# A change to a kernel

A Trainium2 kernel in Tile for eight cores. Each change is traced through the code before it is run; then its result is given, and at the end why.

## The inputs

From the reference program:

~~~python
D_MODEL = 1024
BATCH = 1
SEQ = 1024
DEPTH = 1
HEAD_DIM = 64
ATT_WIDTH = D_MODEL
CONV_WIDTH = D_MODEL
MIX_WIDTH = ATT_WIDTH + CONV_WIDTH
N_Q_HEADS = ATT_WIDTH // HEAD_DIM
N_KV_HEADS = 4
Q_PER_KV = N_Q_HEADS // N_KV_HEADS
KV_WIDTH = N_KV_HEADS * HEAD_DIM
N_CONV_GROUPS = CONV_WIDTH // HEAD_DIM
CONV_K = 31
DILATED_PATTERNS = ((128, 1), (512, 4), (2048, 16))
BLK = 128
NORM_EPS = 1e-6
LN_EPS = 1e-5
SPLIT_SIZES = (ATT_WIDTH, KV_WIDTH, KV_WIDTH, ATT_WIDTH, CONV_WIDTH, CONV_WIDTH, CONV_WIDTH)
IN_COLS = sum(SPLIT_SIZES)
kernel_name = "hybrid_dilated_attn_conformer_conv"
_drawn_inputs = setup_float32
def setup_float32(seed: int = 0) -> dict:
    key = jax.random.key(0)
    ks = jax.random.split(key, 9)
    f32 = jnp.float32
    x = jax.random.normal(ks[0], (BATCH, SEQ, D_MODEL), f32)
    norm_g = 1.0 + 0.02 * jax.random.normal(ks[1], (DEPTH, D_MODEL), f32)
    w_in = jax.random.normal(ks[2], (DEPTH, D_MODEL, IN_COLS), f32) * D_MODEL ** -0.5
    conv_w = jax.random.normal(ks[3], (DEPTH, CONV_K, CONV_WIDTH), f32) * CONV_K ** -0.5
    conv_b = 0.02 * jax.random.normal(ks[4], (DEPTH, CONV_WIDTH), f32)
    conv_ln_g = 1.0 + 0.02 * jax.random.normal(ks[5], (DEPTH, CONV_WIDTH), f32)
    conv_ln_b = 0.02 * jax.random.normal(ks[6], (DEPTH, CONV_WIDTH), f32)
    w_out = jax.random.normal(ks[7], (DEPTH, MIX_WIDTH, D_MODEL), f32) * MIX_WIDTH ** -0.5
    final_norm_g = 1.0 + 0.02 * jax.random.normal(ks[8], (D_MODEL,), f32)
    return {"x": x, "norm_g": norm_g, "w_in": w_in, "conv_w": conv_w, "conv_b": conv_b,
            "conv_ln_g": conv_ln_g, "conv_ln_b": conv_ln_b, "w_out": w_out,
            "final_norm_g": final_norm_g}
def setup_float32(seed=0):
    import zlib
    import numpy as np
    out = dict(_drawn_inputs(seed))
    spreads = {}
    factors = {'norm_g': 5.797,
     'conv_b': 5.997,
     'conv_ln_g': 8.0,
     'conv_ln_b': 8.0,
     'final_norm_g': 3.001}
    for name, (base, spread) in spreads.items():
        noise = np.random.default_rng([zlib.crc32(name.encode()), seed]).standard_normal(out[name].shape)
        drawn = base * np.exp(spread * noise) if base else spread * noise
        out[name] = __import__('jax').numpy.asarray(drawn.astype(out[name].dtype))
    for name, factor in factors.items():
        out[name] = (out[name] * factor).astype(out[name].dtype)
    return out
def setup_inputs():
    return {k: jnp.asarray(v).astype(jnp.bfloat16) for k, v in setup_float32(0).items()}
~~~

## The kernel

This version passes the check below.

~~~python
import math
import ml_dtypes
import numpy as np
import concourse.tile as tile
from concourse import bass, mybir
from concourse.libnrt import PhysicalAddress, get_dma_mask_from_physical, logical_to_physical_core_id
G = [list(range(8))]
BF, F32 = mybir.dt.bfloat16, mybir.dt.float32
ALU = mybir.AluOpType
ACT = mybir.ActivationFunctionType
ET = mybir.EngineType
S, D = 1024, 1024
PAD = 28
def input_shard_spec():
    return {}
def _bf(a):
    return np.asarray(a, np.float32).astype(ml_dtypes.bfloat16)
def _split3(a):
    out, rest = [], np.asarray(a, np.float64)
    for _ in range(3):
        h = _bf(rest).astype(np.float64)
        out.append(h)
        rest = rest - h
    return out
LN2_HI = float(_bf(math.log(2.0)))
ONE_W, TWO_W = -LN2_HI, math.log(2.0) - LN2_HI
def _tables():
    p = np.arange(128)[:, None]
    ident = np.eye(128)
    c = np.arange(256)[None, :]
    nat = np.where((c >= p) & (c <= p + 128), 0.0, -1e30)
    e = 128 + p - c
    res = np.where((e >= 0) & ((e <= 128) | (e % 4 == 0)), 0.0, -1e30)
    q = np.arange(256)[None, :]
    natT = np.where((q >= p) & (q <= p + 128), ONE_W, -1e30)
    eT = q - p
    cnt = np.where(eT >= 0, (eT <= 128).astype(float) + (eT % 4 == 0), 0.0)
    resT = np.where(cnt > 1, TWO_W, np.where(cnt > 0, ONE_W, -1e30))
    i32 = np.concatenate([0.5 * np.eye(32)] * 4, axis=0)
    sel = np.zeros((128, 4, 8))
    for s in range(4):
        for tg in range(8):
            k = 4 * tg + s - 1
            if k >= 0:
                sel[k, s, tg] = 1.0
    perm = np.zeros((128, 4, 128))
    for cc in range(4):
        for pp in range(128):
            perm[32 * cc + pp // 4, cc, pp] = 1.0
    rsel = np.where((np.arange(4)[None, :] == p % 4), 0.0, -1e30)
    oh = np.zeros((128, 4, 32))
    sb_ = np.zeros((128, 4, 128))
    for s in range(4):
        oh[:, s, s % 2::2] = 2.0
        sb_[64 * (s // 2) + s % 2, s, 0:64] = 1.0
        sb_[64 * (s // 2) + 32 + s % 2, s, 64:128] = 1.0
    pair = (p % 64 == np.arange(128)[None, :] % 64).astype(float)
    return _bf(np.concatenate([ident, c - p - 128.0, nat, res, natT, natT[:, :128], resT, i32, sel.reshape(128, 32), perm.reshape(128, 512), rsel, oh.reshape(128, 128), sb_.reshape(128, 512), pair], axis=1))
T_ID, T_REL, T_NAT, T_RES, T_NATT, T_REST, T_I32, T_SEL, T_PERM, T_RSEL, T_OH, T_SB, T_PAIR, T_END = np.cumsum([0, 128, 256, 256, 256, 384, 256, 32, 32, 512, 4, 128, 512, 128]).tolist()
def _slope(head):
    return float(np.float32(2.0 ** (-8.0 * (head + 1) / 16)))
def _slopes():
    return np.asarray([[f * _slope(2 * core + h) for f in (1.0, 4.0) for h in range(2)] for core in range(8)], np.float32)
def _qrows():
    out = np.zeros((8, 33, 2, S), np.float64)
    i = np.arange(S)
    for core in range(8):
        for h in range(2):
            slope = _slope(2 * core + h)
            s3 = _split3(slope)
            for n in range(3):
                out[core, n, h] = s3[n]
                out[core, 3 + n, h] = s3[n]
            for n, t in enumerate(_split3(-slope * i)):
                out[core, 6 + n, h] = t
    return _bf(out)
def _krows():
    out = np.zeros((33, S), np.float64)
    j = np.arange(S)
    out[0:3] = j // 4 * 4
    out[3:6] = j % 4
    out[6:9] = 1.0
    out[32] = 1.0
    return _bf(out)
def _masks(arm):
    base = arm.logical - arm.logical % 8
    me = arm.pa.phys
    phys = [logical_to_physical_core_id(base + r, arm.node_id_4, trn_type="TRN2") for r in range(8)]
    return arm.logical % 8, phys, [get_dma_mask_from_physical(me, p) for p in phys]
def kernel(tc: tile.TileContext, ins: dict, outs: list) -> None:
    nc = tc.nc
    out = outs[0]
    x, w_in, w_out = ins["x"], ins["w_in"][0], ins["w_out"][0]
    pe, act, dve, pool = nc.tensor, nc.scalar, nc.vector, nc.gpsimd
    tab_d = nc.inline_tensor(_tables(), name="tab_d")
    q_d = nc.inline_tensor(_qrows(), name="q_d")
    s_d = nc.inline_tensor(_slopes(), name="s_d")
    k_d = nc.inline_tensor(_krows(), name="k_d")
    with (
        tc.sbuf_pool(name="sb", bufs=1) as sb,
        tc.psum_pool(name="ring", bufs=6) as ring,
        tc.psum_pool(name="op", bufs=2) as opool,
        tc.manual_schedule(),
    ):
        def st(shape, dt, name):
            return sb.tile(shape, dt, name=name)
        def ps(name="ps"):
            return ring.tile([128, 512], F32, name=name, tag="ring")
        pid = nc.sync.partition_id()
        xr = st([128, D], BF, "xr")
        pid_a = nc.gpsimd.partition_id()
        nc.sync.dma_start(out=xr[0:64, :], in_=x[0][bass.ds(pid * 64, 64), :])
        nc.gpsimd.dma_start(out=xr[64:128, :], in_=x[0][bass.ds(512 + pid_a * 64, 64), :])
        half = st([128, 1], F32, "half")
        dve.memset(half[:], -0.5)
        warm = st([128, 1], F32, "warm")
        act.activation(warm[:], half[:], ACT.Exp)
        tab = st([128, T_END], BF, "tab")
        nc.scalar.dma_start(out=tab[:, 0:T_NATT], in_=tab_d[:, 0:T_NATT])
        w_kv = st([128, 8, 512], BF, "w_kv")
        kv_src = w_in[:, 1024:1536].rearrange("(k p) c -> p k c", p=128)
        nc.scalar.dma_start(out=w_kv[:, 0:1, :], in_=kv_src[:, 0:1, :])
        ng = st([8, 128], BF, "ng")
        nc.scalar.dma_start(out=ng[:], in_=ins["norm_g"][0].rearrange("(k p) -> k p", p=128))
        vec = st([128, 128], BF, "vec")
        dve.memset(vec[:], 0.0)
        nc.sync.dma_start(out=w_kv[:, 1:8, :], in_=kv_src[:, 1:8, :])
        def wtile(name):
            return st([128, 8, 128], BF, name)
        def wload(t, off, k0=0, k1=8):
            src = w_in.rearrange("(k p) c -> p k c", p=128)
            nc.sync.dma_start(out=t[:, k0:k1, :], in_=src[:, k0:k1, bass.ds(off, 128)])
        w_q, w_glu, w_val, w_cg, w_g = [wtile(n) for n in ("w_q", "w_glu", "w_val", "w_cg", "w_g")]
        wload(w_q, pid * 128)
        wload(w_glu, 3584 + pid * 128, 0, 2)
        qa = st([128, S], BF, "qa")
        qb = st([128, S], BF, "qb")
        kt = st([128, S], BF, "kt")
        ident = tab[:, T_ID:T_REL]
        ones_f = st([128, 128], F32, "ones_f")
        pool.memset(ones_f[:], 1.0)
        ones_m = st([128, 128], BF, "ones_m")
        pool.memset(ones_m[:], 1.0 / D)
        zz = st([128, 512], BF, "zz")
        dve.memset(zz[:], 0.0)
        wps_ = ps("pewarm")
        def pewarm(n):
            for _ in range(n):
                pe.matmul(wps_[:], lhsT=zz[:, 0:128], rhs=zz[:], start=True, stop=True)
        pewarm(8)
        hs = st([128, 4, S + PAD], BF, "hs")
        pool.memset(hs[:, :, 0:PAD + 3], 0.0)
        hT = [st([128, 8, 2, 128], BF, f"hT{i}") for i in range(4)]
        kvr = st([128, 8, 128], BF, "kvr")
        with tc.collective(replica_groups=G, shared_outs=[t[:] for t in hT] + [kvr[:]], sems=5) as cc:
            sq = st([128, D], F32, "sq")
            ssq = st([128, 2], F32, "ssq")
            act.activation(sq[:, 0:512], xr[:, 0:512], ACT.Square, accum_out=ssq[:, 0:1])
            dve.tensor_tensor_reduce(out=sq[:, 512:1024], in0=xr[:, 512:1024], in1=xr[:, 512:1024], scale=1.0, scalar=D * 1e-6, op0=ALU.mult, op1=ALU.add, accum_out=ssq[:, 1:2])
            rs = st([128, 1], F32, "rs")
            dve.tensor_tensor(out=rs[:], in0=ssq[:, 0:1], in1=ssq[:, 1:2], op=ALU.add)
            pool.tensor_tensor(out=rs[:], in0=rs[:], in1=half[:], op=ALU.pow)
            vps = ps("vps")
            pe.matmul(vps[:, 0:8], lhsT=ng[:], rhs=ident[0:8, 0:8], start=True, stop=True)
            tps = ring.tile([128, 8, 128], BF, name="tps", tag="ring")
            for k in range(8):
                pe.transpose(tps[:, k, :], xr[:, k * 128:(k + 1) * 128], ident)
            pewarm(5)
            vT = st([128, 25], F32, "vT")
            act.copy(vT[:, 0:8], vps[:, 0:8])
            gx = st([128, 8, 128], F32, "gx")
            def gmul(i):
                ks = slice(i * 4, i * 4 + 4)
                dve.tensor_tensor(out=gx[:, ks, :], in0=tps[:, ks, :], in1=vT[:, ks].unsqueeze(2).to_broadcast([128, 4, 128]), op=ALU.mult)
            gmul(0)
            dg0 = st([128, 128], F32, "dg0")
            dve.tensor_scalar(out=dg0[:], in0=ident, scalar1=rs[:], scalar2=math.sqrt(D), op0=ALU.mult, op1=ALU.mult)
            gmul(1)
            pool.tensor_copy(out=w_glu[0:1, 2, 0:1], in_=gx[0:1, 4, 0:1])
            wload(w_glu, 3584 + pid * 128, 2, 8)
            sl = st([128, 4], F32, "sl")
            nc.sync.dma_start(out=sl[:], in_=s_d[bass.ds(pid, 1), :].to_broadcast([128, 4]))
            nc.sync.dma_start(out=vec[24:25, :], in_=ins["conv_b"][:, bass.ds(pid * 128, 128)])
            nc.sync.dma_start(out=vec[8:16, :], in_=ins["conv_ln_g"][0].rearrange("(k p) -> k p", p=128))
            nc.sync.dma_start(out=vec[16:24, :], in_=ins["conv_ln_b"][0].rearrange("(k p) -> k p", p=128))
            rb0 = ps("rb0")
            pe.matmul(rb0[:, 0:128], lhsT=ones_f[:], rhs=dg0[:], start=True, stop=True)
            pewarm(4)
            xt = st([128, 8, 128], BF, "xt")
            for c in range(4):
                ks = slice(c * 2, c * 2 + 2)
                dve.tensor_tensor(out=xt[:, ks, :], in0=gx[:, ks, :], in1=rb0[:, 0:128].unsqueeze(1).to_broadcast([128, 2, 128]), op=ALU.mult)
            for c in range(4):
                inc = cc.remote_dma_broadcast_einops(hT[c][:], xt[:, c * 2:c * 2 + 2, :], remote_sem=cc.sems[c], repeat="R p k t -> S p R k t")
            kvp = [ps("kvp") for _ in range(2)]
            for k in range(8):
                for g in range(4):
                    for a in range(2):
                        c0 = 256 * a + 64 * g
                        pe.matmul(kvp[g // 2][64 * a:64 * a + 64, (g % 2) * 128:(g % 2) * 128 + 128], lhsT=w_kv[:, k, c0:c0 + 64], rhs=xt[:, k, :], start=(k == 0 and g % 2 == 0), stop=(k == 7 and g % 2 == 1), tile_position=(0, 64 * a), skip_group_check=True)
            kvs = st([128, 8, 128], BF, "kvs")
            def twice(i):
                return dict(out=kvs[:, 4 * i:4 * i + 4, :].rearrange("p (g d) t -> p g d t", d=2), in_=kvp[i][:, 0:256].rearrange("p (g t) -> p g t", g=2).unsqueeze(2).to_broadcast([128, 2, 2, 128]))
            act.copy(**twice(0))
            dve.tensor_copy(**twice(1))
            inc2 = cc.remote_dma_broadcast_einops(kvr[:], kvs[:], remote_sem=cc.sems[4], rearrange="R p S t -> S p R t")
            pool.tensor_copy(out=tab[0:1, T_I32:T_I32 + 1], in_=kvs[0:1, 0, 0:1])
            for c in range(4):
                cc.wait_inc(cc.sems[c], inc, acquire=[hT[c][:]])
            cc.wait_inc(cc.sems[4], inc2, acquire=[kvr[:]])
        nc.sync.dma_start(out=tab[:, T_I32:T_END], in_=tab_d[:, T_I32:T_END])
        cw = st([31, 128], BF, "cw")
        nc.sync.dma_start(out=cw[:], in_=ins["conv_w"][0][:, bass.ds(pid * 128, 128)])
        wload(w_val, 2560 + pid * 128)
        nc.sync.dma_start(out=tab[:, T_NATT:T_I32], in_=tab_d[:, T_NATT:T_I32])
        nc.sync.dma_start(out=kt[64:97, :], in_=k_d[:])
        nc.sync.dma_start(out=qa[64:97, :], in_=q_d[bass.ds(pid, 1), :, 0, :].rearrange("o r s -> (o r) s"))
        nc.sync.dma_start(out=qb[64:97, :], in_=q_d[bass.ds(pid, 1), :, 1, :].rearrange("o r s -> (o r) s"))
        wload(w_cg, 4608 + pid * 128)
        wload(w_g, 1536 + pid * 128)
        wo = st([128, 16, D], BF, "wo")
        wo_src = w_out.rearrange("(k p) c -> p k c", p=128)
        for k in (8, 12):
            nc.sync.dma_start(out=wo[:, k:k + 4, :], in_=wo_src[:, k:k + 4, :])
        def mm(p, w, k, n):
            pe.matmul(p[:], lhsT=w[:, k, :], rhs=hT[k // 2][:, :, k % 2, n * 64:(n + 1) * 64], start=(k == 0), stop=(k == 7))
        def project(w, n, name, p=None):
            p = ps(name) if p is None else p
            for k in range(8):
                mm(p, w, k, n)
            return p
        p4 = [(w_q, n, ps("p_q")) for n in range(2)] + [(w_glu, n, opool.tile([128, 512], F32, name="p_glu", tag="o")) for n in range(2)]
        for c in range(4):
            for w, n, p in p4:
                for k in (2 * c, 2 * c + 1):
                    mm(p, w, k, n)
        k2 = st([128, S], BF, "k2")
        q2 = st([128, S], BF, "q2")
        bias = st([128, 4, 256], F32, "bias")
        for i in range(4):
            at = T_NAT if i < 2 else T_RES
            dve.scalar_tensor_tensor(out=bias[:, i, :], in0=tab[:, T_REL:T_NAT], scalar=sl[:, i:i + 1], in1=tab[:, at:at + 256], op0=ALU.mult, op1=ALU.add)
        def bytok(t, n):
            return t[:, n * 512:n * 512 + 512].rearrange("p (r t) -> p r t", r=8)
        for n in range(2):
            dve.tensor_copy(out=bytok(k2[64:128, :], n), in_=kvr[0:64, :, n * 64:n * 64 + 64])
        def kq(n):
            cs = slice(n * 512, (n + 1) * 512)
            act.copy(bytok(kt[0:64, :], n), kvr[0:64, :, n * 64:n * 64 + 64])
            act.mul(qa[0:64, cs], p4[n][2][0:64, :], 0.125)
            act.mul(q2[64:128, cs], p4[n][2][64:128, :], 0.125)
        vt = st([128, S], BF, "vt")
        for n in range(2):
            pool.tensor_copy(out=bytok(vt[64:128, :], n), in_=kvr[64:128, :, n * 64:n * 64 + 64])
        qs = [qa, qb]
        scr = st([128, 256], BF, "scr")
        m1 = [st([128, 2, 4], F32, f"m1{h}") for h in range(2)]
        m2 = [st([128, 2, 4], F32, f"m2{h}") for h in range(2)]
        def smax(p, o, n, which, dst):
            dve.tensor_tensor_reduce(out=scr[:, 0:n], in0=p[:, o:o + n], in1=bias[:, which, 256 - n:256], scale=1.0, scalar=-3e38, op0=ALU.add, op1=ALU.max, accum_out=dst)
        def scores(h, tiles):
            wide = 128 * (h + 1)
            per = 512 // wide
            for t in tiles:
                todo = []
                if t < 2:
                    for i in range(2):
                        b = 4 * h + 2 * t + i
                        lo = max(0, b - 1) * 128
                        n = (b + 1) * 128 - lo
                        todo.append((i * 256, n, slice(b * 128, (b + 1) * 128), slice(lo, lo + n), 0, m1[h], 2 * t + i))
                else:
                    for i in range(per):
                        r = (t - 2) * per + i
                        todo.append((i * wide, wide, bass.ds(r + 512 * h, 128, 4), bass.ds(r, wide, 4), 2, m2[h], r))
                pp = [ps("s") for _ in range(2)]
                for o, n, qc, kc, w, m, col in todo:
                    pe.matmul(pp[0][:, o:o + n], lhsT=qa[0:64, qc], rhs=kt[0:64, kc], start=True, stop=True, tile_position=(0, 0))
                    pe.matmul(pp[1][:, o:o + n], lhsT=q2[64:128, qc], rhs=k2[64:128, kc], start=True, stop=True, tile_position=(64, 0))
                for a in range(2):
                    for o, n, qc, kc, w, m, col in todo:
                        smax(pp[a], o, n, w + a, m[:, a, col:col + 1])
        def permute(h):
            m2b = st([128, 8], BF, f"m2b{h}")
            dve.tensor_copy(out=m2b[:], in_=m2[h][:].rearrange("p a r -> p (a r)"))
            return m2b
        def permute2(h, m2b):
            pp = ps("perm")
            for c in range(4):
                pe.matmul(pp[:, c * 8:c * 8 + 8], lhsT=tab[:, T_PERM + c * 128:T_PERM + (c + 1) * 128], rhs=m2b[:], start=True, stop=True)
            t1 = st([128, 8, 4], F32, f"t1{h}")
            dve.tensor_tensor(out=t1[:], in0=pp[:, 0:32].rearrange("p (c r) -> p c r", r=4), in1=tab[:, T_RSEL:T_OH].unsqueeze(1).to_broadcast([128, 8, 4]), op=ALU.add)
            t2 = st([128, 4, 2], F32, f"t2{h}")
            dve.tensor_reduce(out=t2[:].rearrange("p c a -> p (c a)"), in_=t1[:], axis=mybir.AxisListType.X, op=ALU.max)
            t3 = st([128, 4, 2], F32, f"t3{h}")
            dve.tensor_tensor(out=t3[:], in0=t2[:], in1=m1[h][:].rearrange("p a c -> p c a"), op=ALU.max)
            mb = st([128, 8], BF, f"mb{h}")
            dve.tensor_scalar(out=mb[:], in0=t3[:].rearrange("p c a -> p (c a)"), scalar1=-1.0, scalar2=None, op0=ALU.mult)
            return mb
        def mrow(h, mb):
            cs = slice(h * 512, h * 512 + 512)
            for a in range(2):
                mr = ps("mrow")
                for c in range(4):
                    pe.matmul(mr[96:97, c * 128:(c + 1) * 128], lhsT=mb[:, 2 * c + a:2 * c + a + 1], rhs=ident, start=True, stop=True, tile_position=(0, 96))
                act.copy(qs[a][96:97, cs], mr[96:97, :])
        def nblk(k, q):
            return (slice(k * 128, k * 128 + 128), k, slice(q * 128, q * 128 + 128), T_NATT + 128 * (q - k))
        def rblk(r, ka, qa_):
            return (bass.ds(r + 512 * ka, 128, 4), 8 + 4 * ka + r, bass.ds(r + 512 * qa_, 128, 4), T_REST + 128 * (qa_ - ka))
        BANKS = [
            [[nblk(0, 0), nblk(0, 1), nblk(1, 1), nblk(1, 2)], [nblk(2, 2), nblk(2, 3), nblk(3, 3)], [rblk(r, 0, 0) for r in range(4)]],
            [[nblk(4, 4), nblk(4, 5), nblk(5, 5), nblk(5, 6)], [nblk(6, 6), nblk(6, 7), nblk(7, 7), nblk(3, 4)]]
            + [[rblk(r, 1, 1) if i == 0 else rblk(r, 0, 1) for r in (2 * j, 2 * j + 1) for i in range(2)] for j in range(2)],
        ]
        pT = [[[st([128, 4, 128], BF, f"pT{h}{a}{i}") for i in range(len(BANKS[h]))] for a in range(2)] for h in range(2)]
        sm = [st([128, 512], F32, f"sm{i}") for i in range(3)]
        turn = [0]
        def probs(h, a, on_pe, banks=None):
            qh = qs[a]
            for i, blocks in enumerate(BANKS[h]):
                if banks is not None and i not in banks:
                    continue
                p = ps("st")
                n = 128 * len(blocks)
                base = blocks[0][3]
                if all(bl[3] == base for bl in blocks):
                    mask = tab[:, base:base + 128].unsqueeze(1).to_broadcast([128, 4, 128])
                    cut = lambda t: t.rearrange("p (b q) -> p b q", b=4)
                elif n == 384:
                    mask = tab[:, base:base + 384]
                    cut = lambda t: t
                else:
                    mask = tab[:, base:base + 256].unsqueeze(1).to_broadcast([128, 2, 256])
                    cut = lambda t: t.rearrange("p (b q) -> p b q", b=2)
                if on_pe:
                    pe.matmul(p[:, 0:n], lhsT=ident, rhs=mask, start=True, stop=False, skip_group_check=True)
                j = 0
                while j < len(blocks):
                    kc, vb, qc, off = blocks[j]
                    w = 1
                    if j + 1 < len(blocks) and blocks[j + 1][0] == kc and isinstance(qc, slice):
                        w = 2
                        qc = slice(qc.start, qc.start + 256)
                    pe.matmul(p[:, j * 128:(j + w) * 128], lhsT=kt[0:97, kc], rhs=qh[0:97, qc], start=not on_pe, stop=not on_pe or j + w == len(blocks), skip_group_check=True)
                    j += w
                src = p
                if not on_pe:
                    src = sm[turn[0] % 3]
                    turn[0] += 1
                    dve.tensor_tensor(out=cut(src[:, 0:n]), in0=cut(p[:, 0:n]), in1=mask, op=ALU.add)
                act.activation(pT[h][a][i][:].rearrange("p b q -> p (b q)")[:, 0:n], src[:, 0:n], ACT.Exp)
        oh = tab[:, T_OH:T_SB].rearrange("p (s j) -> p s j", s=4)
        pair = st([128, 128], F32, "pair")
        def pv(h):
            o = opool.tile([128, 512], F32, name="o", tag="o")
            l = ps("l")
            items = [(i, j, bl) for i, blocks in enumerate(BANKS[h]) for j, bl in enumerate(blocks)]
            last = len(items) - 1
            for n, (i, j, (kc, vb, qc, off)) in enumerate(items):
                oc = slice(qc.start - 512 * h, qc.stop - 512 * h) if isinstance(qc, slice) else bass.ds(vb % 4, 128, 4)
                for a in range(2):
                    pe.matmul(o[64 * a:64 * a + 64, oc], lhsT=vx[:, vb, :], rhs=pT[h][a][i][:, j, :], start=(n == 0), stop=(n == last), tile_position=(0, 64 * a), skip_group_check=True)
            parts = [[], []]
            for i, j, (kc, vb, qc, off) in items:
                if isinstance(qc, slice):
                    g = qc.start // 128 - 4 * h
                    parts[g // 2].append((g, slice(0, 128), i, j, slice(0, 128)))
                else:
                    for g in range(4):
                        parts[g // 2].append((g, bass.ds(vb % 4, 32, 4), i, j, slice(32 * g, 32 * g + 32)))
            for n in range(max(len(q) for q in parts)):
                for t in range(2):
                    if n < len(parts[t]):
                        g, oc, i, j, ic = parts[t][n]
                        for a in range(2):
                            at = 64 * t + 32 * a
                            pe.matmul(l[at:at + 32, oc], lhsT=oh[:, g, :], rhs=pT[h][a][i][:, j, ic], start=(n == 0), stop=(n == len(parts[t]) - 1), tile_position=(0, at), skip_group_check=True)
            return o, l
        selb = tab[:, T_SB:T_PAIR].rearrange("p (s j) -> p s j", s=4)
        def recip(h, l):
            rl = st([128, 128], F32, f"rl{h}")
            hl = st([128, 2, 128], BF, f"rhl{h}")
            dve.reciprocal(out=rl[:], in_=l[:, 0:128])
            dve.tensor_copy(out=hl[:, 0, :], in_=rl[:])
            dve.tensor_tensor(out=hl[:, 1, :], in0=rl[:], in1=hl[:, 0, :], op=ALU.subtract)
            return hl
        def spread(hl):
            b = ps("rlb")
            for s in range(4):
                for i in range(2):
                    pe.matmul(b[:, s * 128:(s + 1) * 128], lhsT=selb[:, s, :], rhs=hl[:, i, :], start=(i == 0), stop=(i == 1))
            return b
        tg_ = st([128, S], F32, "tg_")
        hb = st([128, S], BF, "hb")
        kq(0)
        for n in range(2):
            act.activation(tg_[:, n * 512:(n + 1) * 512], p4[2 + n][2][:], ACT.Tanh, scale=0.5)
        kq(1)
        for n in range(2):
            act.copy(qb[0:64, n * 512:n * 512 + 512], q2[64:128, n * 512:n * 512 + 512])
        def val(n):
            return project(w_val, n, "p_val", opool.tile([128, 512], F32, name="p_val", tag="o"))
        def val2(n, p):
            cs = slice(n * 512, (n + 1) * 512)
            dve.scalar_tensor_tensor(out=hb[:, cs], in0=tg_[:, cs], scalar=1.0, in1=p[:], op0=ALU.add, op1=ALU.mult)
        scores(0, (0, 1))
        def shift(n):
            c0, c1 = ((0, 512 + PAD), (512 + PAD, S + PAD))[n]
            turn = 0
            for cg in range(4):
                for s in range(4):
                    lo = PAD + 3 - s
                    a = max(c0, lo)
                    dst, src = hs[32 * s:32 * s + 32, cg, a:c1], hb[32 * cg:32 * cg + 32, a - lo:c1 - lo]
                    if s == 3:
                        act.copy(dst, src)
                    else:
                        eng = nc.sync if turn % 2 == 0 else nc.gpsimd
                        turn += 1
                        eng.dma_start(out=dst, in_=src)
        pv0_ = val(0)
        val2(0, pv0_)
        shift(0)
        scores(0, (2,))
        m2b0 = permute(0)
        vtp = ring.tile([128, 16, 64], BF, name="vtp", tag="ring")
        for b in range(8):
            pe.transpose(vtp[:, b, :], vt[64:128, b * 128:(b + 1) * 128], ident[64:128, 64:128])
        for a in range(2):
            for r in range(4):
                pe.transpose(vtp[:, 8 + 4 * a + r, :], vt[64:128, bass.ds(r + 512 * a, 128, 4)], ident[64:128, 64:128])
        vx = st([128, 16, 64], BF, "vx")
        act.copy(vx[:], vtp[:])
        wps = ps("wps")
        pe.matmul(wps[:, 32:57], lhsT=vec[:], rhs=ident[:, 0:25], start=True, stop=True)
        for s in range(4):
            for cg in range(4):
                pe.matmul(wps[32 * s:32 * s + 32, cg * 8:cg * 8 + 8], lhsT=cw[0:31, 32 * cg:32 * cg + 32], rhs=tab[0:31, T_SEL + 8 * s:T_SEL + 8 * s + 8], start=True, stop=True, tile_position=(0, 32 * s))
        wcs = st([128, 32], F32, "wcs")
        act.copy(wcs[:], wps[:, 0:32])
        act.copy(vT[:, 8:25], wps[:, 40:57])
        wd = st([128, 32, 32], BF, "wd")
        pool.tensor_tensor(out=wd[:], in0=wcs[:].unsqueeze(2).to_broadcast([128, 32, 32]), in1=tab[:, T_I32:T_SEL].unsqueeze(1).to_broadcast([128, 32, 32]), op=ALU.mult)
        pv1_ = val(1)
        val2(1, pv1_)
        shift(1)
        dgk = st([128, 8, 128], BF, "dgk")
        pool.tensor_tensor(out=dgk[:], in0=ident.unsqueeze(1).to_broadcast([128, 8, 128]), in1=vT[:, 8:16].unsqueeze(2).to_broadcast([128, 8, 128]), op=ALU.mult)
        pool.tensor_copy(out=pair[:], in_=tab[:, T_PAIR:T_END])
        for k in (0, 4):
            nc.sync.dma_start(out=wo[:, k:k + 4, :], in_=wo_src[:, k:k + 4, :])
        xh = [st([128, 512], BF, f"xh{n}") for n in range(2)]
        fg = st([128, 512], BF, "fg")
        for c in range(2):
            nc.sync.dma_start(out=fg[c * 64:c * 64 + 64, :], in_=ins["final_norm_g"][c * 512:c * 512 + 512].rearrange("(o d) -> o d", o=1).to_broadcast([64, 512]))
            for n in range(2):
                nc.sync.dma_start(out=xh[n][c * 64:c * 64 + 64, :], in_=x[0][bass.ds(n * 512 + pid * 64, 64), c * 512:c * 512 + 512])
        scores(1, (0, 1))
        csend = st([128, 8, 2, 2, 64], BF, "csend")
        tcg = st([128, S], F32, "tcg")
        for n in range(2):
            cs = slice(n * 512, (n + 1) * 512)
            p = project(w_cg, n, "p_cg", opool.tile([128, 512], F32, name="p_cg", tag="o"))
            act.activation(tcg[:, cs], p[:], ACT.Tanh, scale=0.5)
            dve.scalar_tensor_tensor(out=csend[:, :, 1, n, :], in0=tcg[:, cs].rearrange("p (s t) -> p s t", s=8), scalar=1.0, in1=p[:].rearrange("p (s t) -> p s t", s=8), op0=ALU.add, op1=ALU.mult)
        mb0 = permute2(0, m2b0)
        scores(1, (2, 3))
        m2b1 = permute(1)
        for n in range(2):
            pc = ps("pc")
            for tg in range(8):
                for cg in range(4):
                    c0 = n * 512 + 4 * tg
                    pe.matmul(pc[32 * cg:32 * cg + 32, :], lhsT=wd[:, cg * 8 + tg, :], rhs=hs[:, cg, c0:c0 + 512], start=(tg == 0), stop=(tg == 7), tile_position=(0, 32 * cg))
            if n == 0:
                mrow(0, mb0)
            act.activation(csend[:, :, 0, n, :], pc[:].rearrange("p (s t) -> p s t", s=8), ACT.Identity, bias=vT[:, 24:25])
        crecv = st([128, 8, 2, 128], BF, "crecv")
        with tc.collective(replica_groups=G, shared_outs=[crecv[:]], sems=1) as cc:
            inc = cc.remote_dma_broadcast_einops(crecv[:], csend[:].rearrange("p s a n t -> p s (a n t)"), remote_sem=cc.sems[0], rearrange="R p S t -> S p R t", strict_dest=False)
            cc.wait_inc(cc.sems[0], inc, acquire=[crecv[:]])
        mb1 = permute2(1, m2b1)
        probs(0, 0, False)
        probs(0, 1, False)
        mrow(1, mb1)
        tga = tg_
        sg = st([128, S], F32, "sg")
        def gate(n):
            cs = slice(n * 512, (n + 1) * 512)
            p = project(w_g, n, "p_g")
            act.activation(tga[:, cs], p[:], ACT.Tanh, scale=0.5)
            return p
        def gate2(n, p):
            cs = slice(n * 512, (n + 1) * 512)
            dve.scalar_tensor_tensor(out=sg[:, cs], in0=tga[:, cs], scalar=1.0, in1=p[:], op0=ALU.add, op1=ALU.mult)
        ya = st([128, S], BF, "ya")
        u = tcg
        def ungate(h, o):
            cs = slice(h * 512, h * 512 + 512)
            dve.tensor_tensor(out=u[:, cs], in0=o[:], in1=sg[:, cs], op=ALU.mult)
        def finish(h, b):
            cs = slice(h * 512, h * 512 + 512)
            dve.tensor_tensor(out=ya[:, cs], in0=u[:, cs], in1=b[:], op=ALU.mult)
            t = st([128, 8, 64], BF, f"arecv{h}")
            with tc.collective(replica_groups=G, shared_outs=[t[:]], sems=1) as cc:
                inc = cc.remote_dma_broadcast_einops(t[:], ya[:, cs].rearrange("p (s t) -> p s t", s=8), remote_sem=cc.sems[0], rearrange="R p S t -> S p R t")
                cc.wait_inc(cc.sems[0], inc, acquire=[t[:]])
            return t
        pg0 = gate(0)
        mu = ps("mu")
        for k in range(8):
            pe.matmul(mu[:, 0:128], lhsT=ones_m[:], rhs=crecv[:, k, 0, :], start=(k == 0), stop=(k == 7))
        hc = st([128, 8, 128], BF, "hc")
        dve.tensor_tensor(out=hc[:], in0=crecv[:, :, 0, :], in1=mu[:, 0:128].unsqueeze(1).to_broadcast([128, 8, 128]), op=ALU.subtract)
        hq = st([128, 8, 128], BF, "hq")
        act.activation(hq[:], hc[:], ACT.Square)
        probs(1, 0, False, (0, 1))
        o0, l0 = pv(0)
        probs(1, 0, False, (2, 3))
        vr = ps("vr")
        for k in range(8):
            pe.matmul(vr[:, 0:1], lhsT=hq[:, k, :], rhs=ones_m[:, 0:1], start=(k == 0), stop=(k == 7))
        rv = st([128, 1], F32, "rv")
        dve.tensor_scalar(out=rv[:], in0=vr[:, 0:1], scalar1=1e-5, scalar2=None, op0=ALU.add)
        pool.tensor_tensor(out=rv[:], in0=rv[:], in1=half[:], op=ALU.pow)
        gate2(0, pg0)
        dg = st([128, 128], F32, "dg")
        dve.tensor_scalar(out=dg[:], in0=ident, scalar1=rv[:], scalar2=None, op0=ALU.mult)
        rl0 = recip(0, l0)
        pg1 = gate(1)
        rb = ps("rb")
        pe.matmul(rb[:, 0:128], lhsT=ones_f[:], rhs=dg[:], start=True, stop=True)
        rbs = st([128, 128], BF, "rbs")
        dve.tensor_copy(out=rbs[:], in_=rb[:, 0:128])
        zr = st([128, 8, 128], BF, "zr")
        dve.tensor_tensor(out=zr[:], in0=hc[:], in1=rbs[:].unsqueeze(1).to_broadcast([128, 8, 128]), op=ALU.mult)
        gate2(1, pg1)
        probs(1, 1, True)
        ungate(0, o0)
        b0 = spread(rl0)
        arecv0 = finish(0, b0)
        th = gx
        zg = st([128, 8, 128], BF, "zg")
        yc = st([128, 8, 128], BF, "yc")
        zps = []
        for i in range(2):
            zp = ps("zp")
            for k4 in range(4):
                k = 4 * i + k4
                cs = slice(k4 * 128, k4 * 128 + 128)
                pe.matmul(zp[:, cs], lhsT=dgk[:, k, :], rhs=zr[:, k, :], start=True, stop=False)
                pe.matmul(zp[:, cs], lhsT=vec[:], rhs=ident[:, 16 + k:17 + k].to_broadcast([128, 128]), start=False, stop=True)
            zps.append(zp)
        for i in range(2):
            ks = slice(4 * i, 4 * i + 4)
            zv = zps[i][:].rearrange("p (k t) -> p k t", k=4)
            act.activation(th[:, ks, :], zv, ACT.Tanh, scale=0.5)
            dve.scalar_tensor_tensor(out=zg[:, ks, :], in0=zv, scalar=0.25, in1=crecv[:, ks, 1, :], op0=ALU.mult, op1=ALU.mult)
            dve.scalar_tensor_tensor(out=yc[:, ks, :], in0=th[:, ks, :], scalar=1.0, in1=zg[:, ks, :], op0=ALU.add, op1=ALU.mult)
        o1, l1 = pv(1)
        rl1 = recip(1, l1)
        ungate(1, o1)
        accs = [ps(f"acc{n}") for n in range(2)]
        def wout(n, lhs, k0, ks=range(8)):
            if k0 == 8 and ks[0] == 0:
                pe.matmul(accs[n][:], lhsT=ident, rhs=xh[n][:], start=True, stop=False, skip_group_check=True)
            for k in ks:
                for c in range(2):
                    pe.matmul(accs[n][64 * c:64 * c + 64, :], lhsT=lhs(k), rhs=wo[:, k0 + k, c * 512:(c + 1) * 512], start=False, stop=(k0 == 0 and k == 7), tile_position=(0, 64 * c), skip_group_check=True)
        gath = [st([128, 7, 512], BF, f"gath{n}") for n in range(2)]
        fo_ = [st([128, 512], BF, f"fo{n}") for n in range(2)]
        def tail(n):
            fs = st([128, 1], F32, f"fs{n}")
            act.activation(sq[:, n * 512:(n + 1) * 512], accs[n][:], ACT.Square, accum_out=fs[:])
            fp = ps("fp")
            pe.matmul(fp[:, 0:1], lhsT=pair[:], rhs=fs[:], start=True, stop=True)
            f1 = st([128, 1], F32, f"f1{n}")
            dve.tensor_scalar(out=f1[:], in0=fp[:, 0:1], scalar1=1.0 / D, scalar2=1e-6, op0=ALU.mult, op1=ALU.add)
            pool.tensor_tensor(out=f1[:], in0=f1[:], in1=half[:], op=ALU.pow)
            fo = fo_[n][:]
            dve.scalar_tensor_tensor(out=fo, in0=accs[n][:], scalar=f1[:], in1=fg[:], op0=ALU.mult, op1=ALU.mult)
            return fo
        def gather(cc, n, fo):
            rows = out[0][n * 512:n * 512 + 512].rearrange("(r t) f -> t r f", r=8)
            for arm in tc.SwitchCoreId([ET.Pool, ET.SP], n=256):
                rank, phys, masks = _masks(arm)
                if rank == 0:
                    me0 = arm.pa.phys
                    if n == 0:
                        cc.wait_entry_barrier(synchronizes=[g[:] for g in gath])
                    for c in range(2):
                        nc.sync.dma_start(out=rows[:, 0, c * 512:c * 512 + 512], in_=fo[c * 64:c * 64 + 64, :])
                    for g, (lo, hi) in enumerate(((1, 3), (3, 6), (6, 8))):
                        total = sum(get_dma_mask_from_physical(phys[r], me0).bit_count() for r in range(lo, hi))
                        cc.wait_inc(cc.sems[3 * n + g], total, acquire=[gath[n][:, lo - 1:hi - 1, :]])
                        for c in range(2):
                            nc.sync.dma_start(out=rows[:, lo:hi, c * 512:c * 512 + 512], in_=gath[n][c * 64:c * 64 + 64, lo - 1:hi - 1, :])
                else:
                    pa = PhysicalAddress.from_phys(phys[0], node_id=arm.pa.node_id)
                    cc.remote_dma(gath[n][:, rank - 1, :], fo, remote_sem=cc.sems[3 * n + rank // 3], pid=pa.pnc, routing_id=pa.rid, dma_engine_mask=masks[0])
        wout(0, lambda k: yc[:, k, 0:64], 8)
        b1 = spread(rl1)
        arecv1 = finish(1, b1)
        wout(0, lambda k: arecv0[:, k, :], 0)
        wout(1, lambda k: yc[:, k, 64:128], 8, range(2))
        with tc.collective(replica_groups=G, shared_outs=[g[:] for g in gath], sems=6) as cc:
            fo0 = tail(0)
            wout(1, lambda k: yc[:, k, 64:128], 8, range(2, 8))
            wout(1, lambda k: arecv1[:, k, :], 0)
            gather(cc, 0, fo0)
            gather(cc, 1, tail(1))
~~~

## The check

Each version is built for the chip and then run in the instruction-level simulator with its race detector on. The run must end, and the outputs must be finite and agree with the reference within bounds. A version can fail by a data race, a semaphore race, a deadlock, NaN or inf, wrong values, a read of memory that it has not written, or a refusal by the build. The simulator fills memory that was never written with NaN and refuses most reads of bytes that still belong to an earlier tile. Tile gives a tile its slot at its first write; tiles of one tag take their slots in the order in which the code first writes them, while other ready work may be reordered; a deadlock over slots is found when the kernel is built.

## Change 1, to the kernel above

~~~diff
--- before.py
+++ after.py
@@ -220,8 +220,6 @@
         wload(w_g, 1536 + pid * 128)
         wo = st([128, 16, D], BF, "wo")
         wo_src = w_out.rearrange("(k p) c -> p k c", p=128)
-        for k in (8, 12):
-            nc.sync.dma_start(out=wo[:, k:k + 4, :], in_=wo_src[:, k:k + 4, :])
         def mm(p, w, k, n):
             pe.matmul(p[:], lhsT=w[:, k, :], rhs=hT[k // 2][:, :, k % 2, n * 64:(n + 1) * 64], start=(k == 0), stop=(k == 7))
         def project(w, n, name, p=None):
@@ -448,27 +446,24 @@
         dgk = st([128, 8, 128], BF, "dgk")
         pool.tensor_tensor(out=dgk[:], in0=ident.unsqueeze(1).to_broadcast([128, 8, 128]), in1=vT[:, 8:16].unsqueeze(2).to_broadcast([128, 8, 128]), op=ALU.mult)
         pool.tensor_copy(out=pair[:], in_=tab[:, T_PAIR:T_END])
-        for k in (0, 4):
+        for k in (8, 12):
             nc.sync.dma_start(out=wo[:, k:k + 4, :], in_=wo_src[:, k:k + 4, :])
-        xh = [st([128, 512], BF, f"xh{n}") for n in range(2)]
-        fg = st([128, 512], BF, "fg")
-        for c in range(2):
-            nc.sync.dma_start(out=fg[c * 64:c * 64 + 64, :], in_=ins["final_norm_g"][c * 512:c * 512 + 512].rearrange("(o d) -> o d", o=1).to_broadcast([64, 512]))
-            for n in range(2):
-                nc.sync.dma_start(out=xh[n][c * 64:c * 64 + 64, :], in_=x[0][bass.ds(n * 512 + pid * 64, 64), c * 512:c * 512 + 512])
-        scores(1, (0, 1))
+        scores(1, (0,))
         csend = st([128, 8, 2, 2, 64], BF, "csend")
         tcg = st([128, S], F32, "tcg")
         for n in range(2):
             cs = slice(n * 512, (n + 1) * 512)
             p = project(w_cg, n, "p_cg", opool.tile([128, 512], F32, name="p_cg", tag="o"))
             act.activation(tcg[:, cs], p[:], ACT.Tanh, scale=0.5)
-            dve.scalar_tensor_tensor(out=csend[:, :, 1, n, :], in0=tcg[:, cs].rearrange("p (s t) -> p s t", s=8), scalar=1.0, in1=p[:].rearrange("p (s t) -> p s t", s=8), op0=ALU.add, op1=ALU.mult)
+            if n == 0:
+                scores(1, (1,))
+            pool.scalar_tensor_tensor(out=csend[:, :, 1, n, :], in0=tcg[:, cs].rearrange("p (s t) -> p s t", s=8), scalar=1.0, in1=p[:].rearrange("p (s t) -> p s t", s=8), op0=ALU.add, op1=ALU.mult)
         mb0 = permute2(0, m2b0)
         scores(1, (2, 3))
         m2b1 = permute(1)
+        pcs = [ps("pc") for _ in range(2)]
         for n in range(2):
-            pc = ps("pc")
+            pc = pcs[n]
             for tg in range(8):
                 for cg in range(4):
                     c0 = n * 512 + 4 * tg
@@ -477,9 +472,18 @@
                 mrow(0, mb0)
             act.activation(csend[:, :, 0, n, :], pc[:].rearrange("p (s t) -> p s t", s=8), ACT.Identity, bias=vT[:, 24:25])
         crecv = st([128, 8, 2, 128], BF, "crecv")
+        xh = [st([128, 512], BF, f"xh{n}") for n in range(2)]
+        fg = st([128, 512], BF, "fg")
         with tc.collective(replica_groups=G, shared_outs=[crecv[:]], sems=1) as cc:
             inc = cc.remote_dma_broadcast_einops(crecv[:], csend[:].rearrange("p s a n t -> p s (a n t)"), remote_sem=cc.sems[0], rearrange="R p S t -> S p R t", strict_dest=False)
+            pool.memset(fg[0:1, 0:1], 0.0)
             cc.wait_inc(cc.sems[0], inc, acquire=[crecv[:]])
+        for c in range(2):
+            nc.sync.dma_start(out=fg[c * 64:c * 64 + 64, :], in_=ins["final_norm_g"][c * 512:c * 512 + 512].rearrange("(o d) -> o d", o=1).to_broadcast([64, 512]))
+            for n in range(2):
+                nc.sync.dma_start(out=xh[n][c * 64:c * 64 + 64, :], in_=x[0][bass.ds(n * 512 + pid * 64, 64), c * 512:c * 512 + 512])
+        for k in (0, 4):
+            nc.sync.dma_start(out=wo[:, k:k + 4, :], in_=wo_src[:, k:k + 4, :])
         mb1 = permute2(1, m2b1)
         probs(0, 0, False)
         probs(0, 1, False)
~~~

### Trace

1. The hunks, in order.
 - Hunk 1 drops the early load of `wo[:, 8:16, :]`.
 - Hunk 2 turns the later load from k in (0, 4) into k in (8, 12), removes the `xh` and `fg` tiles and loads, and shortens `scores(1, (0, 1))` to `scores(1, (0,))`.
 - Still in hunk 2, `scores(1, (1,))` goes between the n = 0 activation and its product; that product moves from `dve.scalar_tensor_tensor` to `pool.scalar_tensor_tensor`, with `in1=p[:]...`; both `pc` ring tiles are named before the loop.
 - Hunk 3 creates `xh` and `fg` beside `crecv`, adds `pool.memset(fg[0:1, 0:1], 0.0)` inside the collective, and places the `fg`, `xh` and `wo` 0 to 7 loads after it.

2. Weights `wo`. The readers are `wout(..., 8)` on slices 8 to 15 and `wout(..., 0)` on 0 to 7, both near the end. The new loads write 8 to 11 and 12 to 15 before `scores(1, (0,))`, and 0 to 3 and 4 to 7 after the collective. All sixteen slices are written ahead of `wout(0, lambda k: yc[:, k, 0:64], 8)` in code order, under the same tile. This closes.

3. `fg` and `xh`. The memset writes one element on partition 0; the c = 0 load then writes partitions 0 to 63 and c = 1 writes 64 to 127. The overlap at element [0, 0] is a tracked write after write on one tile. `tail` reads `fg` and `wout` reads `xh` far later. Both names exist before `tail`, `wout` and the memset. The bytes are covered, and the memset is on SBUF, legal for that engine.

4. `scores(1, (1,))` between activation and product. For h = 1, wide = 256. For t = 1, i = 0 gives b = 4 + 2 + 0 = 6, lo = 640, n = 256; i = 1 gives b = 7, lo = 768, n = 256. Destination columns are `2 * t + i` = 2 and 3 of `m1[1]`. With t = 0 filling columns 0 and 1, all four are written before `permute2(1, m2b1)`. The values do not change.
 The two `ps("s")` tiles come from the ring, while `p` of `w_cg` sits in `opool`. Does splitting exhaust slots? The `p_cg` tile of n = 0 holds one of the two "o" slots until its product, and `scores` takes only ring slots that `smax` frees. No cycle appears there.

5. `pcs`. The two tiles are made up front, but a slot comes at first write. For n = 0 the matmuls write pc0, then `mrow(0, mb0)` writes two ring tiles, then for n = 1 pc1 is written. First-write order matches the code's order of writes, with six ring slots. Nothing changes in use.

6. The product's engine. The passing form was `dve.scalar_tensor_tensor(out=csend[:, :, 1, n, :], ..., in1=p[:]...)`. The new line begins `pool.scalar_tensor_tensor`. Here `pool = nc.gpsimd`, and `p` is returned by `project(w_cg, n, "p_cg", opool.tile([128, 512], F32, name="p_cg", tag="o"))`. Which memory is that? `tc.psum_pool(name="op", bufs=2) as opool`, so `p` is PSUM, as a matmul output must be. `in0` is `tcg`, SBUF, and `out` is `csend`, SBUF; only `in1` is at issue.
 The Trainium skill's PSUM page states that GpSimd cannot touch PSUM at all, and that any GpSimd operation with a PSUM operand fails the compiler back end's verifier. Is the operand perhaps rerouted, as engine-agnostic operations are? No: the call names `nc.gpsimd` explicitly, so nothing picks another engine.
 Do other Pool lines of the kernel read PSUM? `pool.tensor_tensor` for `wd` reads `wcs`, copied out of `wps` by `act.copy`; the `dgk` product reads `vT`, also SBUF; `pool.tensor_copy` on `w_glu` reads `gx`. Each takes SBUF, and the new line is the only Pool one on a matmul bank.

7. The remaining place, the collective. `csend[:, :, 1, n, :]` is written for n = 0 and 1 before `cc.remote_dma_broadcast_einops` sends it; the half at index 0 is written by the `ACT.Identity` activation. The send has all its sources. The memset is the sole new Pool instruction between the send and the wait, and does not touch `crecv` or `csend`. The loads moved after the collective keep their tile dependencies.

8. Weighing. The moved loads, the split scores, the early names and the memset all close. The product on GpSimd with a PSUM input is certain on every schedule and is met while the instruction is built or verified, before any simulated run. The forecast is that the build refuses the kernel at `pool.scalar_tensor_tensor(... in1=p[:] ...)`, an operand that engine cannot reach.

Verdict before the run: the build refuses it (chance of passing: 2 in 100).

### Result

The version was refused by the build.

~~~text
ValueError: I-553: Engine Pool is invalid for TensorScalarPtr instruction. Must be DVE. A scalar_tensor_tensor runs only on the Vector engine (DVE), and the compiler refuses the program. Use nc.vector.scalar_tensor_tensor
~~~

## Why change 1 failed

Another version passed the same check. Against the failing version:

~~~diff
--- before.py
+++ after.py
@@ -451,13 +451,16 @@
         scores(1, (0,))
         csend = st([128, 8, 2, 2, 64], BF, "csend")
         tcg = st([128, S], F32, "tcg")
+        sg = st([128, S], F32, "sg")
         for n in range(2):
             cs = slice(n * 512, (n + 1) * 512)
             p = project(w_cg, n, "p_cg", opool.tile([128, 512], F32, name="p_cg", tag="o"))
             act.activation(tcg[:, cs], p[:], ACT.Tanh, scale=0.5)
             if n == 0:
                 scores(1, (1,))
-            pool.scalar_tensor_tensor(out=csend[:, :, 1, n, :], in0=tcg[:, cs].rearrange("p (s t) -> p s t", s=8), scalar=1.0, in1=p[:].rearrange("p (s t) -> p s t", s=8), op0=ALU.add, op1=ALU.mult)
+            act.copy(sg[:, cs], p[:])
+            pool.tensor_scalar(out=tcg[:, cs], in0=tcg[:, cs], scalar1=1.0, scalar2=None, op0=ALU.add)
+            pool.tensor_tensor(out=csend[:, :, 1, n, :], in0=tcg[:, cs].rearrange("p (s t) -> p s t", s=8), in1=sg[:, cs].rearrange("p (s t) -> p s t", s=8), op=ALU.mult)
         mb0 = permute2(0, m2b0)
         scores(1, (2, 3))
         m2b1 = permute(1)
@@ -489,7 +492,6 @@
         probs(0, 1, False)
         mrow(1, mb1)
         tga = tg_
-        sg = st([128, S], F32, "sg")
         def gate(n):
             cs = slice(n * 512, (n + 1) * 512)
             p = project(w_g, n, "p_g")
~~~

The build stops at the product that change 1 moved from `dve.scalar_tensor_tensor` to `pool.scalar_tensor_tensor`, writing `csend[:, :, 1, n, :]`. The deciding rule comes from the message: that call becomes a `TensorScalarPtr` instruction, which must be on DVE, and `pool` is `nc.gpsimd`. Opcode and engine alone decide it, so no order of events, slot or semaphore matters. The `dve` form in the passing kernel was legal because it named the Vector engine.

A second fault sits in the same call. `in1=p[:]` is a tile from `opool`, made by `tc.psum_pool`, and the Trainium skill's PSUM page says that GpSimd operations with a PSUM operand are refused. The message does not mention this operand; a Pool form of this product that the builder accepted, still reading `p`, is not run.

The repair removes both. `act.copy(sg[:, cs], p[:])` takes the bank to SBUF on the Scalar engine. `pool.tensor_scalar(...)` adds 1.0 to `tcg` in place, and `pool.tensor_tensor(...)` multiplies by `sg`. The value is still (tanh + 1) times `p`. The fused call is gone and no Pool operand lies in PSUM, so this is a cure and not a silenced check.

On a chip. The build refuses this version, so no program exists and nothing reaches a chip.

The trace in hindsight. The outcome was reached with the wrong reason. Step 6 found the right line, but rested the refusal on "only `in1` is at issue". That is false: the message rejects the instruction itself on Pool, whatever memory its operands lie in. Step 8 repeats it as "an operand that engine cannot reach"; the reported fault is an opcode that must be on DVE.

The PSUM operand is a real second fault by the skill page, and the passing version no longer has it. The engine of the opcode was never questioned. The numbers of step 4 recount correctly: b = 6 and 7, lo = 640 and 768, n = 256. The pass of the other version settles, for the simulator, the split scores, the moved loads and the early `pcs`, which it keeps.

To carry over. When an elementwise call is moved to GpSimd, check first that the engine has that instruction (`scalar_tensor_tensor` runs only on DVE), and then separately that no operand is in PSUM.
